# Two-layer transformer: stick-breaking attention with convolution, then top-128 sparse attention

A Trainium2 kernel in Tile, and a series of changes to it. Each change is traced through the code, then its result is given.

The kernel runs two layers, each a mixing block followed by a gated feed-forward block, over 512 tokens of width 1024. The large matrix products run on TensorE in float32r, with weights and activations split into a high and a low part so that near-fp32 precision is kept. Most intermediate operands are views of one SBUF tile, `arena`, cut by `self.R` at offsets in KB per partition, so one byte range serves several operands in turn. The projections call `slot()` as they issue matmuls, and `after` queues side work (scores, softmax, transposes, value products) a stated number of slots later. The order of these calls fixes the order of the code, tracked dependencies order the engines by it, and in layer 1 `tc.manual_schedule(engines=L1_ORDER)` covers PE, DVE, Activation and Pool.

## The inputs

The reference program's inputs, by name, type and shape:

~~~text
x: float32 [1, 512, 1024]
norm_mix: float32 [2, 1024]
norm_ffn: float32 [2, 1024]
ev_w_in: float32 [1, 1024, 3072]
ev_conv_w: float32 [1, 3, 512]
ev_w_out: float32 [1, 1024, 1024]
od_w_in: float32 [1, 1024, 2120]
od_q_gain: float32 [1, 64]
od_k_gain: float32 [1, 64]
od_w_out: float32 [1, 1024, 1024]
rel_bias: float32 [32, 16]
ffn_w_gate: float32 [2, 1024, 2816]
ffn_w_up: float32 [2, 1024, 2816]
ffn_w_down: float32 [2, 2816, 1024]
~~~

## The kernel

This version passes the check below. Parts that the changes do not touch are left out, as marked.

~~~python
import math
from contextlib import ExitStack
import numpy as np
import concourse.bass as bass
from concourse import mybir
F32 = mybir.dt.float32
F32R = mybir.dt.float32r
ALU = mybir.AluOpType
AF = mybir.ActivationFunctionType
PSUM = bass.MemoryType.PSUM
DRAM = bass.MemoryType.DRAM
P = 128
S = 512
D = 1024
KC = D // P
TB = S // P
HID = 2816
HC = HID // P
WARM = 24
ORDER = None
RATE0, LAG0 = 0.8, 5
LAGR_FFN, LAGR_MIX = 5, 7
L1_ORDER = {mybir.EngineType.PE, mybir.EngineType.DVE, mybir.EngineType.Activation,
            mybir.EngineType.Pool}
LAG_W, LAG_KI, LAG_DOT, LAG_CH, LAG_TK, LAG_TQ, LAG_T1, LAG_N, LAG_C, LAG_LO, LAG_P, EXPS = 3, 8, 5, 4, 8, 6, 4, 8, 11, 2, 3, 1
LAG_Z = 14
LAG_K, T1P, B2, LAG_KLO, P1 = 2, 3, 'adbc', 2, 0
EARLY, SQ_ACT = 3, 0
DOT_PACE = 1
DBL_ACT, K_POOL = True, False
PACE = (4.8, 5.0, 5.3)
NORM_POOL, NORM_ACT = (1,), (3,)
Q_POOL = ((1,), (2, 3))
EPS = 1e-6
NEG = -1e30
FILL = -3e38
TAKEN = -3.4e38
ARENA_KB = 104.5
EARLY = 2
T1P = 4
LAG_K = 3
NORM_POOL = (0, 1)
NORM_ACT = (3,)
LAG_CH = 4
LAG_TQ = 5
Q_POOL = ((2,), (2, 3))
B2 = 'dbca'
LAG_N = 8
LAG_TK = 8
LAGR_FFN = 6
LAG_KLO = 1
LAG_Z = 14
LAG_W = 4
LAG_C = 11
LAG_DOT = 5
K_POOL = False
def rel_buckets():
    d = np.arange(S)
    exact = 16
    df = np.maximum(d, 1).astype(np.float32)
    large = exact + (np.log(df / np.float32(exact)).astype(np.float32)
                     / np.float32(math.log(128 / exact)) * np.float32(16)).astype(np.int32)
    b = np.where(d < exact, d, np.minimum(large, 31))
    oh = np.zeros((32, S), np.float32)
    oh[b, d] = 1.0
    return oh
class Net:
    def __init__(self, tc, I, onehot, out):
        self.tc, self.nc, self.I, self.oh, self.out = tc, tc.nc, I, onehot, out
    def R(self, off_kb, *dims):
        n = 1
        for d in dims:
            n *= d
        o = int(off_kb * 256)
        r, f = self.arena[:, o:o + n], self.arena.bitcast(F32)[:, o:o + n]
        if len(dims) == 2:
            r = r.rearrange("p (a b) -> p a b", a=dims[0])
            f = f.rearrange("p (a b) -> p a b", a=dims[0])
        elif len(dims) == 3:
            r = r.rearrange("p (a b c) -> p a b c", a=dims[0], b=dims[1])
            f = f.rearrange("p (a b c) -> p a b c", a=dims[0], b=dims[1])
        elif len(dims) == 4:
            r = r.rearrange("p (a b c d) -> p a b c d", a=dims[0], b=dims[1], c=dims[2])
            f = f.rearrange("p (a b c d) -> p a b c d", a=dims[0], b=dims[1], c=dims[2])
        return r, f
    def mm3(self, ps, wh, wl, xh, xl, first, last):
        mm = self.nc.tensor.matmul
        mm(ps, wh, xh, start=first, stop=False)
        mm(ps, wh, xl, start=False, stop=False)
        mm(ps, wl, xh, start=False, stop=last)
    def weights(self, src, kk, n, lo=None):
        if self.split_ahead:
            want, w = self.split_ahead.pop(0)
            assert want == (kk, n)
            self.after(LAG_W, self.split_next)
            return w
        return self.new_weights(src, kk, n, lo)
    def plan(self, tiles):
        self.todo, self.split_ahead = list(tiles), []
        for _ in range(2):
            self.split_next()
    def split_next(self):
        if self.todo:
            t = self.todo.pop(0)
            self.split_ahead.append((t[1:3], self.new_weights(*t)))
    def fm_tiles(self, W, col0, ncols, kc, gcols, per, pair, lo):
        tiles = []
        for b0 in range(0, ncols, gcols * pair):
            for k0 in range(0, kc, per):
                kk = min(per, kc - k0)
                for g0 in range(b0, min(b0 + gcols * pair, ncols), gcols):
                    gc = min(gcols, ncols - g0)
                    tiles.append((W[k0 * P:(k0 + kk) * P, col0 + g0:col0 + g0 + gc].rearrange(
                        "(k p) n -> p k n", p=P), kk, gc, lo))
        return tiles
    def tm_tiles(self, W, col0, kc, lo):
        return [(W[k0 * P:(k0 + 2) * P, col0:col0 + 512].rearrange("(k p) n -> p k n", p=P),
                 2, 512, lo) for k0 in range(0, kc, 2)]
    def new_weights(self, src, kk, n, lo):
        nc = self.nc
        raw = self.wraw.tile([P, kk, n], F32, name="raw", tag="raw")
        nc.sync.dma_start(raw, src)
        wh = self.wsp.tile([P, kk, n], F32R, name="wh", tag="wh")
        wl = self.wsp.tile([P, kk, n], F32R, name="wl", tag="wl")
        nc.scalar.copy(wh, raw)
        (lo or nc.vector).tensor_tensor(wl, raw, wh.bitcast(F32), op=ALU.subtract)
        return wh, wl
    def acc(self, name="acc"):
        self.turn = (self.turn + 1) % len(self.banks)
        return self.bank(self.banks[self.turn], name)
    def bank(self, tag, name):
        return self.pp.tile([P, S], F32, name=name, tag=tag, bufs=2 if tag == "z" else 1)
    def few_banks(self, few):
        self.banks = few or B2
        self.turn = -1
    def split(self, h, src, g=None, eng=None):
        nc = self.nc
        hr, hf, lr = h
        if g is None:
            nc.scalar.copy(hr, src)
            nc.vector.tensor_tensor(lr, src, hf, op=ALU.subtract)
        else:
            nc.scalar.activation(hr, src, AF.Copy, scale=g)
            nc.vector.scalar_tensor_tensor(lr, src, g, hf, op0=ALU.mult, op1=ALU.subtract)
    def proj_fm(self, W, col0, ncols, xs, evac, n0=0, lo=None, gcols=256, per=4, pair=1):
        N = S - n0
# ... lines 147 to 169 left out
    def proj_tm(self, W, col0, xs, evac, lo=None):
        ps = [self.acc() for _ in range(TB)]
        kc = len(xs)
        mm = self.nc.tensor.matmul
        for k0 in range(0, kc, 2):
            wh, wl = self.weights(
                W[k0 * P:(k0 + 2) * P, col0:col0 + 512].rearrange("(k p) n -> p k n", p=P),
                2, 512, lo)
            for tb in range(TB):
                t = slice(tb * P, (tb + 1) * P)
                for k in range(2):
                    c = k0 + k
                    h, l = xs[c]
                    mm(ps[tb], h[:, t], wh[:, k], start=c == 0, stop=False)
                    mm(ps[tb], h[:, t], wl[:, k], start=False, stop=False)
                    mm(ps[tb], l[:, t], wh[:, k], start=False, stop=c == kc - 1)
                    if c == kc - 1:
                        evac(tb, ps[tb])
                    self.slot()
    def slot(self):
        self.slots += 1
        due = sorted((e for e in self.events if e[0] <= self.slots), key=lambda e: e[:2])
        self.events = [e for e in self.events if e[0] > self.slots]
        for e in due:
            e[2]()
        for st in self.streams:
            st[2] = min(st[2] + st[1], 2.0)
            while st[2] >= 1 and self.step(st):
                st[2] -= 1
    def step(self, st):
        if not st[3]:
            return next(st[0], False)
        with self.tc.high_priority(offset=st[3]):
            return next(st[0], False)
    def after(self, n, fn, key=0):
        self.events.append((self.slots + n, key, fn))
    def stream(self, gen, rate, ahead=0):
        st = [gen, rate, 0.0, ahead]
        self.streams.append(st)
        return st
    def drain(self, st, until=None):
        while st[0].gi_frame is not None and not (until and until()):
            self.slot()
    def stats_add(self, c):
# ... lines 214 to 217 left out
        sq = self.cst.tile([P, S], F32, name="sqx", tag="sqx")
# ... lines 219 to 224 left out
    def newton(self, y, v, t, src=None):
        nc = self.nc
        nc.vector.tensor_tensor(t, y, y, op=ALU.mult)
        nc.vector.scalar_tensor_tensor(t, t, -0.5, v, op0=ALU.mult, op1=ALU.mult)
        nc.vector.scalar_tensor_tensor(y, t, 1.5, y, op0=ALU.add, op1=ALU.mult)
    def rstd_mm(self):
        nc = self.nc
        ps = self.bank("z", "pstat")
        nc.tensor.matmul(ps, self.ones, self.ssq, start=True, stop=True)
        v = self.cst.tile([P, S], F32, name="sqx", tag="sqx")
        nc.vector.tensor_scalar(v, ps, 1.0 / D, EPS, op0=ALU.mult, op1=ALU.add)
        nc.scalar.activation(self.rbc, v, AF.Abs_reciprocal_sqrt)
        self.newton(self.rbc, v, self.ssq)
        self.after(8, self.rstd_cols)
    def rstd_cols(self):
        nc = self.nc
        pc = self.bank("z", "pstat")
        for tb in range(TB):
            nc.tensor.matmul(pc[:, tb:tb + 1], self.rbc[0:1, tb * P:(tb + 1) * P],
                             self.ones[0:1, 0:1], start=True, stop=True)
        nc.vector.tensor_copy(self.rcol, pc[:, 0:TB])
    def setup(self):
        nc, I = self.nc, self.I
        cst = self.cst
        self.ones = cst.tile([P, P], F32, name="ones")
        nc.vector.memset(self.ones, 1.0)
        self.zero = cst.tile([P, 1], F32, name="zero")
        nc.vector.memset(self.zero, 0.0)
        self.ssq = cst.tile([P, S], F32, name="ssq")
# ... lines 254 to 256 left out
        self.eye = cst.tile([P, P], F32R, name="eye")
        nc.vector.tensor_copy(self.eye, one)
        self.ident = self.eye.bitcast(F32)
        self.xT = cst.tile([P, KC, S], F32, name="xT")
        self.rbc = cst.tile([P, S], F32, name="rbc")
        self.rcol = cst.tile([P, TB], F32, name="rcol")
        self.rq = cst.tile([P, 2 * TB], F32, name="rq")
        self.arena = cst.tile([P, int(ARENA_KB * 256)], F32R, name="arena")
        rows, self.rows2 = self.ssq[0:16, 0:P], self.ssq[0:32, P:2 * P]
        self.cols = cst.tile([P, 48], F32, name="cols")
# ... lines 267 to 285 left out
    def g_mix(self, layer, c):
        return self.cols[:, layer * 8 + c:layer * 8 + c + 1]
    def g_ffn(self, layer, c):
        return self.cols[:, 16 + layer * 8 + c:16 + layer * 8 + c + 1]
    def bias_table(self):
        nc, I = self.nc, self.I
        with self.tc.tile_pool(name="bt", bufs=1) as bp:
            rb = bp.tile([32, 16], F32, name="rb")
            nc.scalar.dma_start(rb, I["rel_bias"])
            oh = bp.tile([32, S], F32, name="oh")
# ... lines 296 to 298 left out
            ft = bp.tile([16, 640], F32, name="ft")
            nc.vector.memset(ft, NEG)
            nc.vector.tensor_copy(ft[:, 127:639], ps[0:16, :])
            self.F = self.dram.tile([16, 640], F32, name="F")
            nc.scalar.dma_start(self.F, ft)
    def load_x(self, xp):
        nc = self.nc
        xr = self.I["x"].rearrange("o (b p) d -> p (o b) d", p=P)
        xt = xp.tile([P, TB, D], F32, name="x_tm")
# ... lines 308 to 318 left out
    def first_rstd(self, xp):
        nc = self.nc
        xt = self.x_tm
        ss = xp.tile([P, TB], F32, name="ss")
        junk = xp.tile([P, D], F32, name="junk")
# ... lines 324 to 327 left out
        t = xp.tile([P, TB], F32, name="t4")
# ... lines 329 to 333 left out
        dg = xp.tile([P, S], F32, name="dg")
# ... lines 335 to 341 left out
    def stack(self, dsts, ps, eng=None, lag=0):
        nc = self.nc
        rows = [(slice(64 * e, 64 * e + 64), slice(64 - 64 * e, 128 - 64 * e)) for e in range(2)]
        for (r, f), (own, oth) in zip(dsts, rows):
            nc.scalar.copy(r[own], ps[own])
        def low():
            for (r, f), (own, oth) in zip(dsts, rows):
                (eng or nc.vector).tensor_tensor(r[oth], ps[own], f[own], op=ALU.subtract)
        if lag:
            self.after(lag, low, -1)
        else:
            low()
    def qk(self, z, qs, kd, kl, e, stop=True):
        own = slice(64 * e, 64 * e + 64)
        self.nc.tensor.matmul(z, qs, kd, start=True, stop=False)
        self.nc.tensor.matmul(z, qs[own], kl[own], start=False, stop=stop)
    def stick(self, heads, keys, sp, state):
        nc = self.nc
        outs = {}
        def first(h, qb, ws):
# ... lines 362 to 367 left out
            om = sp.tile([P, nk + 1], F32, name="om", tag=f"om{qb}", bufs=1)
            be = sp.tile([P, nk], F32, name="be", tag=f"be{qb}", bufs=2)
# ... lines 370 to 381 left out
        def second(h, ws):
# ... lines 383 to 385 left out
            def turn(kbs, j):
                self.turns += 1
                pt = self.bank("tb"[self.turns % 2] if state["acc"] else "t", "pt")
                wh = sp.tile([P, S], F32R, name="wth", tag="wth", bufs=4)
                wl = sp.tile([P, S], F32R, name="wtl", tag="wtl", bufs=4)
# ... lines 391 to 399 left out
            def prod(kbs, wh, wl, place):
                for kb in kbs:
                    a = slice(place[kb], place[kb] + (TB - kb) * P)
                    v = self.vs[:, kb, h]
                    nc.tensor.matmul(po[:, kb * P:], v, wh[:, a], start=kb == 0, stop=False)
                    nc.tensor.matmul(po[:, kb * P:], v, wl[:, a], start=False, stop=kb == 2)
# ... lines 406 to 418 left out
            if e == 0:
                outs[i] = sp.tile([P, S], F32, name="o", tag="o")
            tmp = sp.tile([P, S], F32, name="ptmp", tag="ptmp")
# ... lines 422 to 444 left out
    def layer0_mix(self):
        nc, I = self.nc, self.I
        W = I["ev_w_in"][0]
# ... lines 448 to 453 left out
        with self.tc.tile_pool(name="xin", bufs=1) as xp:
# ... lines 455 to 474 left out
        with self.tc.tile_pool(name="l0", bufs=1) as sp:
            def ev_v(tb, ps):
                v = ps.rearrange("p (h d) -> p h d", d=64)
                self.split((vv[:, tb, :, 0], vvf[:, tb, :, 0], vv[:, tb, :, 1]), v,
                           g=self.rcol[:, tb:tb + 1])
            def k_proj(i):
                b = 64 + 6 * i
                (kd, kdf), kl = self.R(b, 2, S), self.R(b + 4, S)[0]
                def ev_k(m, ps):
                    kt = sp.tile([P, S], F32, name="kt", tag="ct0")
                    nc.vector.tensor_tensor(kt, ps, self.rbc, op=ALU.mult)
                    for e in range(2):
                        own, oth = slice(64 * e, 64 * e + 64), slice(64 - 64 * e, 128 - 64 * e)
                        nc.scalar.copy(kd[own, e], kt[own])
                        nc.gpsimd.tensor_copy(kd[oth, e], kt[own])
                        nc.vector.tensor_tensor(kl[own], kt[own], kdf[own, e], op=ALU.subtract)
# ... lines 491 to 495 left out
            def conv_chunk(j):
                t = sp.tile([P, S], F32, name="ct", tag="ct0")
                g = sp.tile([P, S + 2], F32, name="cg", tag="cg")
                y = sp.tile([P, S], F32, name="cy", tag="cy")
                ah, ahf = self.R(48 + 4 * j, S)
                al = self.R(50 + 4 * j, S)[0]
                def ev_c(m, ps):
                    nc.vector.tensor_tensor(t, ps, self.rbc, op=ALU.mult)
                    nc.vector.tensor_tensor(t, t, self.rbc, op=ALU.mult)
                    nc.gpsimd.memset(g[:, 0:2], 0.0)
                def ev_u(m, ps):
                    nc.vector.tensor_tensor(g[:, 2:], ps, t, op=ALU.mult)
                    w = [self.cols[:, 32 + 4 * tap + j:33 + 4 * tap + j] for tap in range(3)]
                    nc.scalar.activation(y, g[:, 0:S], AF.Copy, scale=w[0])
                    nc.vector.scalar_tensor_tensor(y, g[:, 1:S + 1], w[1], y, op0=ALU.mult,
                                                   op1=ALU.add)
                    nc.vector.scalar_tensor_tensor(y, g[:, 2:S + 2], w[2], y, op0=ALU.mult,
                                                   op1=ALU.add)
                    nc.vector.tensor_tensor(y, y, self.rbc, op=ALU.mult)
                def ev_b(m, ps):
                    nc.vector.tensor_tensor(y, ps, y, op=ALU.mult)
                    self.split((ah, ahf, al), y)
                for col, ev in ((2048, ev_c), (2560, ev_u), (1536, ev_b)):
                    self.proj_fm(W, col + j * P, P, xs, ev, gcols=P, per=8)
                conv.append((ah, al))
            def more_keys():
                state["k"] += 1
            st = self.stream(self.stick(heads, keys, sp, state), RATE0)
            for i in range(4):
                keys.append(k_proj(i))
                self.after(LAG0, more_keys)
                if i == 0:
                    self.proj_tm(W, 1024, xs, ev_v)
                    self.after(LAG0, lambda: state.update(v=True))
                    self.few_banks("ad")
                    state["acc"] = True
# ... lines 532 to 537 left out
            self.residual_proj(I["ev_w_out"][0], att + conv, self.xh3,
                               lambda c: self.g_ffn(0, c), pair=2)
    def residual_proj(self, W, ins, out3, gain, scale_r=False, tmp=None, pair=1, part=False,
                      lo=None):
        nc = self.nc
        def ev(m, ps):
            if scale_r:
                t = tmp.tile([P, S], F32, name="rt", tag="ft")
                nc.vector.tensor_tensor(t, ps, self.rbc, op=ALU.mult)
                nc.vector.tensor_tensor(self.xT[:, m], self.xT[:, m], t, op=ALU.add)
            else:
                nc.vector.tensor_tensor(self.xT[:, m], self.xT[:, m], ps, op=ALU.add)
            if not part:
                self.split(out3(m), self.xT[:, m], g=gain(m))
                self.stats_add(m)
        self.proj_fm(W, 0, D, ins, ev, pair=pair, lo=lo)
        if not part:
            self.after(LAGR_MIX if scale_r else LAGR_FFN, self.rstd_mm)
    def ffn(self, layer, xs, g0):
        nc, I = self.nc, self.I
        Wg, Wu, Wd = I["ffn_w_gate"][layer], I["ffn_w_up"][layer], I["ffn_w_down"][layer]
        last = layer == 1
        with self.tc.tile_pool(name=f"ffn{layer}", bufs=2) as fp:
            extra = fp.tile([P, 8 * S], F32R, name="extra", bufs=1)
# ... lines 562 to 565 left out
            for c0 in range(0, HC, 2):
                sil = [None, None]
                def ev_g(m, ps):
                    t = fp.tile([P, S], F32, name="ft", tag="ft")
                    nc.vector.tensor_tensor(t, ps, self.rbc, op=ALU.mult)
                    s = fp.tile([P, S], F32, name="fs", tag="fs")
                    nc.scalar.activation(s, t, AF.Silu)
                    sil[m] = s
                def ev_u(m, ps):
                    p = fp.tile([P, S], F32, name="fp", tag="fp")
                    nc.vector.tensor_tensor(p, ps, sil[m], op=ALU.mult)
                    (h, hf), l = hid[c0 + m]
                    self.split((h, hf, l), p)
                self.proj_fm(Wg, c0 * P, 256, xs, ev_g)
                self.proj_fm(Wu, c0 * P, 256, xs, ev_u)
                if last and c0 < 2 * KC:
                    ps = self.bank("z", "pstat")
                    for tb in range(TB):
                        t = slice(tb * P, (tb + 1) * P)
                        nc.tensor.transpose(ps[:, t], self.xT[:, c0 // 2, t], self.ident)
                    nc.vector.tensor_copy(self.xT[:, c0 // 2], ps)
            if not last:
                self.plan(self.fm_tiles(Wd, 0, D, HC, 256, 4, 1, None) + self.l1_tiles())
                self.residual_proj(Wd, gs, self.xh3, lambda c: self.g_mix(1, c), scale_r=True,
                                   tmp=fp)
                return
            for half in range(2):
                def ev_d(tb, ps):
                    o = fp.tile([P, S], F32, name="fo", tag="fo")
                    nc.vector.scalar_tensor_tensor(
                        o.rearrange("p (c j) -> p c j", c=4), ps.rearrange("p (c j) -> p c j", c=4),
                        self.rcol[:, tb:tb + 1],
                        self.xT[:, 4 * half:4 * half + 4, tb * P:(tb + 1) * P],
                        op0=ALU.mult, op1=ALU.add)
                    eng = nc.sync if tb % 2 else nc.scalar
                    eng.dma_start(self.out[0, tb * P:(tb + 1) * P, half * 512:(half + 1) * 512], o)
                self.proj_tm(Wd, half * 512, gs, ev_d)
    def l1_tiles(self):
        nc, W, Wo = self.nc, self.I["od_w_in"][0], self.I["od_w_out"][0]
        return (self.fm_tiles(W, 2048, 72, KC, 72, KC, 1, nc.vector)
                + self.fm_tiles(W, 1536, 512, KC, 256, 4, 1, nc.vector)
                + self.tm_tiles(W, 1024, KC, nc.gpsimd) + self.tm_tiles(W, 0, KC, nc.gpsimd)
                + self.tm_tiles(W, 512, KC, nc.gpsimd)
                + self.fm_tiles(Wo[0:512], 0, D, 4, 256, 4, 1, nc.gpsimd)
                + self.fm_tiles(Wo[512:1024], 0, D, 4, 256, 4, 1, nc.vector))
    def layer1_mix(self):
        nc, I, tc = self.nc, self.I, self.tc
        W = I["od_w_in"][0]
        xs = self.xs
        lo = nc.gpsimd
        (kih, kihf), kil = self.R(32, S), self.R(34, S)[0]
        qis, qisf = self.R(36, 8, 384)
        vz, vzf = self.R(32, 4160)
        vs, vsf = self.R(32.25, TB, 4, 2, 2 * 64)
        vs, vsf = vs[:, :, :, :, 0:64], vsf[:, :, :, :, 0:64]
        (kh, khf), kl = self.R(56.5, 4, S), self.R(64.5, 4, S)[0]
        qs, qsf = self.R(72.5, 16, S)
        ah, ahf = self.R(0, KC, S)
        al = self.R(16, KC, S)[0]
        with ExitStack() as es:
            sp = es.enter_context(tc.tile_pool(name="l1", bufs=2))
            es.enter_context(tc.manual_schedule(engines=L1_ORDER))
            wide = [lambda qb=qb: sp.tile([P, 4, (qb + 1) * P], F32, name="L", tag=f"L{qb}", bufs=1)
                    for qb in range(TB)]
            score = [None] + [wide[qb]()[:, 0] for qb in (1, 2)] + [self.ssq]
            mask = [None] + [sp.tile([P, (qb + 1) * P], F32R, name=f"mask{qb}", bufs=1)
                             for qb in (1, 2, 3)]
            eye = self.eye
            wcol = sp.tile([P, 3, 8], F32, name="wcol", bufs=1)
            r2 = sp.tile([P, TB], F32, name="r2", bufs=1)
            gk = sp.tile([P, 1], F32, name="gk", bufs=1)
            nc.vector.tensor_tensor(gk, self.cols[:, 45:46], self.cols[:, 46:47], op=ALU.mult)
            Wo = I["od_w_out"][0]
            kiw = sp.tile([P, S], F32, name="kiw", tag="tmp", bufs=1)
            def ev_ki(m, ps):
                def f():
                    nc.vector.tensor_tensor(kiw[0:72], ps, self.rbc[0:72, :], op=ALU.mult)
                    for j in range(2):
                        rr = slice(64 * j, 64 * j + 64)
                        nc.scalar.copy(kih[rr], kiw[0:64, :])
                        nc.vector.tensor_tensor(kil[rr], kiw[0:64, :], kihf[0:64], op=ALU.subtract)
                self.after(LAG_KI, f)
                self.after(LAG_KI + 4, head_weights)
            def head_weights():
                pw = self.bank("z", "pstat")
                for qb in range(1, TB):
                    nc.tensor.transpose(pw[:, qb * 8:qb * 8 + 8], kiw[64:72, qb * P:(qb + 1) * P],
                                        self.ident[64:72, 64:72])
                for qb in range(1, TB):
                    nc.vector.tensor_scalar(wcol[:, qb - 1], pw[:, qb * 8:qb * 8 + 8],
                                            self.rcol[:, qb:qb + 1], 0.125 * 8 ** -0.5,
                                            op0=ALU.mult, op1=ALU.mult)
                nc.vector.tensor_tensor(r2, self.rcol, self.rcol, op=ALU.mult)
                nc.vector.tensor_scalar(r2, r2, 1.0 / 64, None, op0=ALU.mult)
            self.proj_fm(W, 2048, 72, xs, ev_ki, gcols=72, per=KC, lo=nc.vector)
            def dot(qb, h):
                nk = (qb + 1) * P
                z = self.bank("z", "z")[:, 0:nk]
                self.qk(z, qis[:, h, (qb - 1) * P:qb * P], kih[:, 0:nk], kil[:, 0:nk], h % 2)
                rl = sp.tile([P, S], F32, name="rl", tag="rb", bufs=4)[:, 0:nk]
                nc.scalar.activation(rl, z, AF.Relu)
                self.after(1, lambda: add_score(qb, h, rl), -1)
            def add_score(qb, h, rl):
                sc, w = score[qb], wcol[:, qb - 1, h:h + 1]
                if h == 0:
                    nc.vector.tensor_scalar(sc, rl, w, None, op0=ALU.mult)
                else:
                    nc.vector.scalar_tensor_tensor(sc, rl, w, sc, op0=ALU.mult, op1=ALU.add)
                if h == 7:
                    nk = (qb + 1) * P
                    d = sc[:, qb * P:nk]
                    nc.gpsimd.affine_select(out=d, in_=d, pattern=[[-1, P]],
                                            compare_op=ALU.is_ge, fill=FILL, base=0,
                                            channel_multiplier=1)
            def ev_qi(m, ps):
                self.stack([(qis[:, 2 * m + e], qisf[:, 2 * m + e]) for e in range(2)], ps)
                if m == 0:
                    dots["next"] = self.slots + LAG_DOT
                for qb in (1, 2, 3):
                    for e in range(2):
                        dots["next"] = t = max(dots["next"] + DOT_PACE, self.slots + 2)
                        self.after(int(t) - self.slots, lambda qb=qb, e=e: dot(qb, 2 * m + e))
                    dots[qb] = int(t) + 2
            dots = {}
            self.proj_fm(W, 1536, 512, xs, ev_qi, n0=P, lo=nc.vector)
            def largest(qb):
                w8[qb] = sp.tile([P, 8], F32, name=f"w8{qb}", bufs=2)
                nc.vector.max(w8[qb], score[qb])
            def take(qb, last):
                nc.vector.match_replace(out=score[qb], in_to_replace=w8[qb],
                                        in_values=score[qb], imm_value=TAKEN)
                if last:
                    nc.vector.tensor_scalar(mask[qb], score[qb], -3.2e38, NEG, op0=ALU.is_gt,
                                            op1=ALU.mult)
            w8 = {}
            for qb, pace in zip((1, 2, 3), PACE):
                for r in range(16):
                    t = dots[qb] - self.slots + int(pace * r)
                    self.after(t, lambda qb=qb: largest(qb), 5)
                    self.after(t + 1, lambda qb=qb, r=r: take(qb, r == 15), 4)
            def squares(hn, tb, ps, raw, nh):
                if tb == 0:
                    for i in "ayt":
                        hn[i] = sp.tile([P, TB, 8], F32, name="hn_" + i, bufs=1)[:, :, 0:nh]
                if nh * 64 <= SQ_ACT:
                    def part(h0):
                        junk = sp.tile([P, S], F32, name="sq", tag="tmp", bufs=1)[:, 0:64]
                        for h in range(h0, h0 + 4):
                            nc.scalar.activation(junk, raw[:, h], AF.Square,
                                                 accum_out=hn["a"][:, tb, h:h + 1])
                    for h0 in range(0, nh, 4):
                        self.after(1 + h0 // 4, lambda h0=h0: part(h0), 8)
                    return
                sq = (sp.tile([P, S], F32, name="sq", tag="tmp", bufs=1) if tb % 2 else
                      self.cst.tile([P, S], F32, name="sqx", tag="sqx"))[:, 0:nh * 64]
                nc.scalar.activation(sq, ps, AF.Square)
                self.after(1, lambda: nc.vector.tensor_reduce(
                    hn["a"][:, tb], sq.rearrange("p (h d) -> p h d", d=64),
                    axis=mybir.AxisListType.X, op=ALU.add), -1)
            def head_norm(hn, raw, dst, nh, pace):
                a, y, t = hn["a"], hn["y"], hn["t"]
                def chain():
                    nc.vector.tensor_tensor(a, a, r2.unsqueeze(2).to_broadcast([P, TB, nh]),
                                            op=ALU.mult)
                    nc.vector.tensor_scalar(a, a, EPS, None, op0=ALU.add)
                    nc.scalar.activation(y, a, AF.Abs_reciprocal_sqrt)
                def chain2():
                    self.newton(y, a, t)
                    nc.vector.tensor_tensor(y, y, self.rcol.unsqueeze(2).to_broadcast([P, TB, nh]),
                                            op=ALU.mult)
                def norm(tb):
                    nc.gpsimd.tensor_tensor(dst[tb], raw[tb],
                                            y[:, tb].unsqueeze(2).to_broadcast([P, nh, 64]),
                                            op=ALU.mult)
                self.after(2, chain, -1)
                self.after(LAG_CH, chain2, -1)
                for tb in range(TB):
                    self.after(LAG_CH + 1 + int(pace * tb), lambda tb=tb: norm(tb), 7)
                return LAG_CH + 1 + int(pace * 4)
            def turn(src, c, tag):
                pt = self.bank(tag, "pt")
                for tb in range(TB):
                    nc.tensor.transpose(pt[:, tb * P:(tb + 1) * P], src[tb][:, c * P:(c + 1) * P],
                                        self.ident)
                return pt
            def new_tiles():
                return [sp.tile([P, S], F32, name="qn", tag=f"n{tb}", bufs=1) for tb in range(TB)]
            kn, hk, h0, h1 = new_tiles(), {}, {}, {}
            def ev_kv(tb, ps):
                d = kn[tb].rearrange("p (g two d) -> p g two d", g=4, two=2)
                nc.scalar.copy(d[:, :, 1], ps[:, 0:256].rearrange("p (g d) -> p g d", d=64))
                squares(hk, tb, ps[:, 0:256], d[:, :, 1], 4)
                v = ps[:, 256:512].rearrange("p (g d) -> p g d", d=64)
                self.split((vs[:, tb, :, 0], vsf[:, tb, :, 0], vs[:, tb, :, 1]), v,
                           g=self.rcol[:, tb:tb + 1])
            self.after(LAG_Z, lambda: nc.gpsimd.memset(
                vzf.rearrange("p (n d) -> p n d", d=64)[:, ::2], 0.0))
            self.proj_tm(W, 1024, xs, ev_kv, lo=lo)
            d = [t.rearrange("p (g two d) -> p g two d", g=4, two=2) for t in kn]
            t = head_norm(hk, [t[:, :, 1] for t in d], [t[:, :, 0] for t in d], 4, 1)
            def double(tb):
                (nc.scalar.copy if DBL_ACT else nc.vector.tensor_copy)(d[tb][:, :, 1], d[tb][:, :, 0])
            def turn_k(g):
                pt = turn(kn, g, "to"[g % 2])
                if K_POOL:
                    src = sp.tile([P, S], F32, name="qt", tag="tmp", bufs=1)
                    nc.scalar.activation(src, pt, AF.Copy, scale=gk)
                    nc.scalar.copy(kh[:, g], src)
                    nc.gpsimd.tensor_tensor(kl[:, g], src, khf[:, g], op=ALU.subtract)
                    return
                nc.scalar.activation(kh[:, g], pt, AF.Copy, scale=gk)
                self.after(LAG_KLO, lambda: nc.vector.scalar_tensor_tensor(
                    kl[:, g], pt, gk, khf[:, g], op0=ALU.mult, op1=ALU.subtract), -1)
            for tb in range(TB):
                self.after(t - 3 + tb, lambda tb=tb: double(tb), -1)
            for g in range(4):
                self.after(t + LAG_TK + 2 * g, lambda g=g: turn_k(g), 2)
            def turn_q(qn, hf, c, tag):
                pt = turn(qn, c, tag)
                if c in Q_POOL[hf]:
                    src, eng = sp.tile([P, S], F32, name="qt", tag="tmp", bufs=1), nc.gpsimd
                    nc.scalar.copy(src, pt)
                else:
                    src, eng = pt, nc.vector
                self.stack([(qs[:, h], qsf[:, h]) for h in (8 * hf + 2 * c, 8 * hf + 2 * c + 1)],
                            src, eng, LAG_LO)
            q0 = [None]
            def ev_q0(tb, ps):
                if tb == 0:
                    q0[0] = new_tiles()
                nc.scalar.copy(q0[0][tb], ps)
                squares(h0, tb, ps, q0[0][tb].rearrange("p (h d) -> p h d", d=64), 8)
            self.proj_tm(W, 0, xs, ev_q0, lo=lo)
            heads = lambda ts: [t.rearrange("p (h d) -> p h d", d=64) for t in ts]
            t = head_norm(h0, heads(q0[0]), heads(q0[0]), 8, 1.7)
            for c in range(4):
                self.after(t + LAG_TQ + 2 * c, lambda c=c: turn_q(q0[0], 0, c, "to"[c % 2]), 2)
            order = [(qb, g) for g in range(4) for qb in range(TB)]
            bias, us = {}, [{} for _ in order]
            def logits(n, r):
                (qb, g), u = order[n], us[n]
                nk = (qb + 1) * P
                t = slice(qb * P, nk)
                h = 4 * g + r
                if r == 0:
                    u["mx"] = sp.tile([P, TB], F32, name="mx", bufs=3)
                    u["sm"] = sp.tile([P, TB], F32, name="sm", bufs=3)
                    u["ls"] = wide[qb]()
                if not qb:
                    bias[h] = sp.tile([P, S], F32, name="bias", tag="rb", bufs=4)
                    nc.sync.dma_start(bias[h], bass.AP(tensor=self.F.tensor,
                                                       offset=self.F.offset + h * 640,
                                                       ap=[[1, P], [1, S]]))
                z = self.bank("z", "z")[:, 0:nk]
                self.qk(z, qs[:, h, t], kh[:, g, 0:nk], kl[:, g, 0:nk], h % 2, not qb)
                if qb:
                    nc.tensor.matmul(z, eye, mask[qb], start=False, stop=True)
                nc.vector.tensor_tensor_reduce(out=u["ls"][:, r], in0=z,
                                               in1=bias[h][:, 0:nk][:, ::-1],
                                               scale=1.0, scalar=FILL, op0=ALU.add,
                                               op1=ALU.max, accum_out=u["mx"][:, r:r + 1])
            def exps(n, rs):
                ls, mx, sm = us[n]["ls"], us[n]["mx"], us[n]["sm"]
                if rs[0] == 0:
                    nc.vector.tensor_scalar(mx, mx, -1.0, None, op0=ALU.mult)
                for r in rs:
                    nc.scalar.activation(ls[:, r], ls[:, r], AF.Exp, bias=mx[:, r:r + 1],
                                         accum_out=sm[:, r:r + 1])
            def norms(n, rs):
                ls, sm = us[n]["ls"], us[n]["sm"]
                nk = (order[n][0] + 1) * P
                if rs[0] == 0:
                    nc.vector.reciprocal(sm, sm)
                for r in rs:
                    if r in NORM_POOL:
                        nc.gpsimd.tensor_tensor(ls[:, r], ls[:, r],
                                                sm[:, r:r + 1].to_broadcast([P, nk]), op=ALU.mult)
                    elif r in NORM_ACT:
                        nc.scalar.activation(ls[:, r], ls[:, r], AF.Copy, scale=sm[:, r:r + 1])
                    else:
                        nc.vector.tensor_scalar(ls[:, r], ls[:, r], sm[:, r:r + 1], None,
                                                op0=ALU.mult)
            def turn_p(n, kb):
                u = us[n]
                self.turns += 1
                pt = self.bank("tbd"[self.turns % 3], "pt")
                for r in range(4):
                    nc.tensor.transpose(pt[:, r * P:(r + 1) * P],
                                        u["ls"][:, r, kb * P:(kb + 1) * P], self.ident)
                i = self.turns % 4
                if n >= 8 and i >= 2:
                    ph, pl = (sp.tile([P, S], F32R, name="pT", tag=f"n{2 * i - 4 + j}", bufs=1)
                              for j in range(2))
                    phf = ph.bitcast(F32)
                else:
                    o = (48.25, 52.25, 8, 12)[i]
                    (ph, phf), pl = self.R(o, S), self.R(o + 2, S)[0]
                nc.scalar.copy(ph, pt)
                self.after(LAG_LO, lambda: nc.vector.tensor_tensor(pl, pt, phf, op=ALU.subtract), -1)
                u[kb] = [p.rearrange("p (c e q) -> p c e q", c=2, e=2) for p in (ph, pl)]
            def prod(n, kb):
                (qb, g), u = order[n], us[n]
                if kb == 0:
                    u["po"] = self.bank("oc"[n % 2], "po")[:, 0:256]
                o = (kb * 4 + g) * 256
                ph, pl = u[kb]
                for e in range(2):
                    vh, vl = (vz[:, c - 64 * e:c - 64 * e + 128] for c in (o + 64, o + 192))
                    self.mm3(u["po"], vh, vl, ph[:, :, e], pl[:, :, e], kb == e == 0,
                             kb == qb and e == 1)
            def keep(n):
                qb, g = order[n]
                t = slice(qb * P, (qb + 1) * P)
                c = slice(2 * g, 2 * g + 2)
                po = us[n]["po"].rearrange("p (c q) -> p c q", c=2)
                nc.scalar.copy(ah[:, c, t], po)
                self.after(LAG_K, lambda: nc.vector.tensor_tensor(
                    al[:, c, t], po, ahf[:, c, t], op=ALU.subtract), -2)
            for n, (qb, g) in enumerate(order):
                b = 4 * n + 32 - EARLY
                for r in range(4):
                    self.after(b + r, lambda n=n, r=r: logits(n, r), 0)
                for r in range(4):
                    self.after(b + 4 + r // EXPS, lambda n=n, r=r: exps(n, (r,)), 0.5)
                    self.after(b + LAG_N + r // 2, lambda n=n, r=r: norms(n, (r,)), 3)
                for kb in range(qb + 1):
                    self.after(b + LAG_C + kb, lambda n=n, kb=kb: turn_p(n, kb), 1)
                    self.after(b + LAG_C + LAG_P + kb, lambda n=n, kb=kb: prod(n, kb), 2)
                self.after(b + LAG_C + LAG_P + qb + 1, lambda n=n: keep(n), -1)
            start = self.slots + 32 - EARLY
            q1 = []
            def ev_q1(tb, ps):
                if tb == 0:
                    q1.extend(new_tiles())
                nc.scalar.copy(q1[tb], ps)
                squares(h1, tb, ps, q1[tb].rearrange("p (h d) -> p h d", d=64), 8)
            self.proj_tm(W, 512, xs, ev_q1, lo=lo)
            self.few_banks("a")
            t = head_norm(h1, heads(q1), heads(q1), 8, 1)
            for c in range(4):
                self.after(t + LAG_T1 + int(T1P * c), lambda c=c: turn_q(q1, 1, c, "a"), 4)
            while self.slots < start + 4 * 8 + LAG_C + LAG_P + 4 + P1:
                self.slot()
            out3 = [self.R(72 + 2 * c, S) + (self.R(88 + 2 * c, S)[0],) for c in range(KC)]
            half = [(ah[:, c], al[:, c]) for c in range(KC)]
            self.residual_proj(Wo[0:512], half[0:4], None, None, part=True)
            while self.slots < start + 4 * len(order) + LAG_C + LAG_P + 4:
                self.slot()
            self.few_banks(None)
            self.residual_proj(Wo[512:1024], half[4:8], lambda c: out3[c],
                               lambda c: self.g_ffn(1, c))
        self.ffn(1, [(o[0], o[2]) for o in out3], 0)
    def run(self):
        tc = self.tc
        with ExitStack() as es:
            self.cst = es.enter_context(tc.tile_pool(name="cst", bufs=1))
            self.dram = es.enter_context(tc.tile_pool(name="dram", bufs=1, space=DRAM))
            self.wraw = es.enter_context(tc.tile_pool(name="wraw", bufs=3))
            self.wsp = es.enter_context(tc.tile_pool(name="wsp", bufs=3))
            self.pp = es.enter_context(tc.tile_pool(name="pp", bufs=1, space=PSUM))
# ... lines 926 to 931 left out
            x3 = [self.R(2 * c, S) + (self.R(16 + 2 * c, S)[0],) for c in range(KC)]
            self.xh3 = lambda c: x3[c]
            self.xs = [(o[0], o[2]) for o in x3]
            self.layer0_mix()
            self.ffn(0, self.xs, 32)
            self.layer1_mix()
_INS = ['x', 'norm_mix', 'norm_ffn', 'ev_w_in', 'ev_conv_w', 'ev_w_out', 'od_w_in', 'od_q_gain',
        'od_k_gain', 'od_w_out', 'rel_bias', 'ffn_w_gate', 'ffn_w_up', 'ffn_w_down']
def kernel(**inputs):
    import concourse.bacc as _bacc
    import concourse.tile as _tile
    from concourse.bass_utils import run_bass_kernel_spmd as _run
    nc = _bacc.Bacc("TRN2", target_bir_lowering=False, num_devices=1)
    arrays, I = {}, {}
    for name in _INS:
        a = np.ascontiguousarray(inputs[name])
        arrays[f"in_{name}_dram"] = a
        I[name] = nc.dram_tensor(f"in_{name}_dram", a.shape, mybir.dt.from_np(a.dtype),
# ... lines 950 to 952 left out
    onehot = nc.dram_tensor("in_onehot_dram", oh.shape, F32, kind="ExternalInput").ap()
    out = nc.dram_tensor("out_0_dram", (1, S, D), F32, kind="ExternalOutput").ap()
# ... lines 955 to 959 left out
~~~

## The check

Each version is built for the chip and then run in the instruction-level simulator with its race detector on. The run must end, and the outputs must be finite and agree with the reference within bounds. A version can fail by a data race (a PSUM bank conflict among them), a semaphore race, a deadlock, NaN or inf, wrong values, a read of memory that it has not written, or a refusal by the build. The simulator fills memory that was never written with NaN and refuses most reads of bytes that still belong to an earlier tile. Tile gives a tile its slot at its first write; tiles of one tag take their slots in the order in which the code first writes them, while other ready work may be reordered; a deadlock over slots is found when the kernel is built.

## Change 1, to the kernel above

~~~diff
--- before.py
+++ after.py
@@ -35,7 +35,7 @@
 NEG = -1e30
 FILL = -3e38
 TAKEN = -3.4e38
-ARENA_KB = 104.5
+ARENA_KB = 104
 EARLY = 2
 T1P = 4
 LAG_K = 3
@@ -615,11 +615,10 @@
         lo = nc.gpsimd
         (kih, kihf), kil = self.R(32, S), self.R(34, S)[0]
         qis, qisf = self.R(36, 8, 384)
-        vz, vzf = self.R(32, 4160)
-        vs, vsf = self.R(32.25, TB, 4, 2, 2 * 64)
-        vs, vsf = vs[:, :, :, :, 0:64], vsf[:, :, :, :, 0:64]
-        (kh, khf), kl = self.R(56.5, 4, S), self.R(64.5, 4, S)[0]
-        qs, qsf = self.R(72.5, 16, S)
+        vs, vsf = self.R(32, TB, 4, 2 * 64)
+        vs, vsf = (v.rearrange("p t g (a d) -> p t g a d", a=2) for v in (vs, vsf))
+        (kh, khf), kl = self.R(56, 4, S), self.R(64, 4, S)[0]
+        qs, qsf = self.R(72, 16, S)
         ah, ahf = self.R(0, KC, S)
         al = self.R(16, KC, S)[0]
         with ExitStack() as es:
@@ -758,8 +757,6 @@
                 v = ps[:, 256:512].rearrange("p (g d) -> p g d", d=64)
                 self.split((vs[:, tb, :, 0], vsf[:, tb, :, 0], vs[:, tb, :, 1]), v,
                            g=self.rcol[:, tb:tb + 1])
-            self.after(LAG_Z, lambda: nc.gpsimd.memset(
-                vzf.rearrange("p (n d) -> p n d", d=64)[:, ::2], 0.0))
             self.proj_tm(W, 1024, xs, ev_kv, lo=lo)
             d = [t.rearrange("p (g two d) -> p g two d", g=4, two=2) for t in kn]
             t = head_norm(hk, [t[:, :, 1] for t in d], [t[:, :, 0] for t in d], 4, 1)
@@ -853,34 +850,42 @@
                     nc.tensor.transpose(pt[:, r * P:(r + 1) * P],
                                         u["ls"][:, r, kb * P:(kb + 1) * P], self.ident)
                 i = self.turns % 4
-                if n >= 8 and i >= 2:
-                    ph, pl = (sp.tile([P, S], F32R, name="pT", tag=f"n{2 * i - 4 + j}", bufs=1)
-                              for j in range(2))
-                    phf = ph.bitcast(F32)
-                else:
-                    o = (48.25, 52.25, 8, 12)[i]
-                    (ph, phf), pl = self.R(o, S), self.R(o + 2, S)[0]
+                o = (48, 52, 40, 44)[i]
+                (ph, phf), pl = self.R(o, S), self.R(o + 2, S)[0]
                 nc.scalar.copy(ph, pt)
                 self.after(LAG_LO, lambda: nc.vector.tensor_tensor(pl, pt, phf, op=ALU.subtract), -1)
-                u[kb] = [p.rearrange("p (c e q) -> p c e q", c=2, e=2) for p in (ph, pl)]
+                u[kb] = ph, pl
             def prod(n, kb):
                 (qb, g), u = order[n], us[n]
                 if kb == 0:
-                    u["po"] = self.bank("oc"[n % 2], "po")[:, 0:256]
-                o = (kb * 4 + g) * 256
+                    u["po"] = self.bank("oc"[n % 2], "po")
+                v = vs[:, kb, g].rearrange("p a d -> p (a d)")
                 ph, pl = u[kb]
-                for e in range(2):
-                    vh, vl = (vz[:, c - 64 * e:c - 64 * e + 128] for c in (o + 64, o + 192))
-                    self.mm3(u["po"], vh, vl, ph[:, :, e], pl[:, :, e], kb == e == 0,
-                             kb == qb and e == 1)
+                nc.tensor.matmul(u["po"], v, ph, start=kb == 0, stop=False)
+                nc.tensor.matmul(u["po"], v, pl, start=False, stop=kb == qb)
+            sums = []
             def keep(n):
                 qb, g = order[n]
                 t = slice(qb * P, (qb + 1) * P)
                 c = slice(2 * g, 2 * g + 2)
-                po = us[n]["po"].rearrange("p (c q) -> p c q", c=2)
-                nc.scalar.copy(ah[:, c, t], po)
-                self.after(LAG_K, lambda: nc.vector.tensor_tensor(
-                    al[:, c, t], po, ahf[:, c, t], op=ALU.subtract), -2)
+                po = us[n]["po"]
+                low = self.rbc[64 * (n % 2):64 * (n % 2) + 64]
+                if n == 0:
+                    sums.append(self.cst.tile([P, S], F32, name="sqx", tag="sqx"))
+                o = sums[0][:, 256 * (n % 2):256 * (n % 2) + 256].rearrange(
+                    "p (c q) -> p c q", c=2)
+                nc.scalar.copy(low, po[64:128])
+                def both():
+                    a, b = (x.rearrange("p (c e q) -> p c e q", c=2, e=2) for x in (po[0:64], low))
+                    for e in range(2):
+                        nc.vector.tensor_tensor(o[64 * e:64 * e + 64], a[:, :, e], b[:, :, e],
+                                                op=ALU.add)
+                self.after(1, both, -2)
+                def high():
+                    nc.scalar.copy(ah[:, c, t], o)
+                self.after(2, high, -2)
+                self.after(2 + LAG_K, lambda: nc.vector.tensor_tensor(
+                    al[:, c, t], o, ahf[:, c, t], op=ALU.subtract), -2)
             for n, (qb, g) in enumerate(order):
                 b = 4 * n + 32 - EARLY
                 for r in range(4):
~~~

The change drops the zero-padded `vz` view, multiplies by each `vs` block's high and low halves as one 128-wide operand, and adds the two result halves through `self.rbc` and an `sqx` tile. Two things are to be checked: whether no reader still needs the earlier contents of `self.rbc` and `sqx` when `keep` runs, and whether `qis` is fully read before `ph` and `pl` reuse its bytes.

In layer 1, `f` in `ev_ki` reads `self.rbc` 8 slots after `ev_ki`, and `rstd_cols` reads it 15 slots after layer 0's feed-forward. Both `residual_proj` calls leave `scale_r` False, and `rstd_mm`, queued by the second, rewrites `rbc` for the second `ffn`. The last `squares` tile on `sqx` is that of `tb` 2 in `ev_q1`: written at slot 29 of the `proj_tm` at 512, reduced at 30. On that count `keep(n)` stands at 4n + 45 + qb, so `both` first writes `sums[0]` at 46, when both earlier contents are dead. The halves alternate by `n % 2`: `keep(n + 2)` comes at least 6 slots after `keep(n)`, the last read of `o` 5 after it. The subtracts for n = 7 and n = 15 come at 81 and 113, one slot after the bounds of the waiting loops, 80 and 112; their chunks are the third and fourth inputs of each output projection, which calls `slot()` as it issues matmuls.

`qis` fills 36 to 48 KB; `ph` and `pl` reach 40 to 48. `ev_qi` queues 24 `dot` calls at least one slot apart, the last at most 29 slots after its projection. Two `proj_tm` calls of 32 slots follow, then 41 slots to the first `turn_p`: 105. Every read is issued first, and the tracked dependency on `arena` holds the overwrite behind it.

Verdict: it passes the check.

Result: the version passed the check.

## Change 2, to the kernel above

~~~diff
--- before.py
+++ after.py
@@ -758,8 +758,6 @@
                 v = ps[:, 256:512].rearrange("p (g d) -> p g d", d=64)
                 self.split((vs[:, tb, :, 0], vsf[:, tb, :, 0], vs[:, tb, :, 1]), v,
                            g=self.rcol[:, tb:tb + 1])
-            self.after(LAG_Z, lambda: nc.gpsimd.memset(
-                vzf.rearrange("p (n d) -> p n d", d=64)[:, ::2], 0.0))
             self.proj_tm(W, 1024, xs, ev_kv, lo=lo)
             d = [t.rearrange("p (g two d) -> p g two d", g=4, two=2) for t in kn]
             t = head_norm(hk, [t[:, :, 1] for t in d], [t[:, :, 0] for t in d], 4, 1)
~~~

The change removes the delayed `nc.gpsimd.memset` that wrote zero into every other 64-column block of `vzf`. Two things are to be checked: whether the blocks beside `vs` that `prod` reads through `vz` add nothing to `po`, and whether every byte of `vz` that `prod` reads has been written before that read.

`prod` cuts 128-column windows from `vz`: for `e` = 0 the 64 value columns and the 64 after them, for `e` = 1 the 64 before them and the value columns. A matmul computes `lhsT.T @ rhs`, as the Trainium skill's TensorE page states, so the 64 neighbouring columns feed the other head's 64 partitions of `po`. In `vz`, `ev_kv` writes only `vs[:, tb, :, 0]` and `vs[:, tb, :, 1]`, 64 columns of every 128. After the diff nothing in `layer1_mix` clears the blocks between. For `kb` = `g` = `e` = 0 the block after the high values is `kih[:, 128:192]`. Its product with `ph` is added into partitions 64 to 127.

Every byte of `vz` has been written. `kih`, `kil` and `qis` fill 32 to 48 KB on all 128 partitions, and `conv_chunk(0)` wrote 48 to 50 KB, which covers the last 64 columns. The reads therefore give finite index keys and queries, and layer 0 data in that last block, not NaN. They enter the same sums as the values, `keep` copies `po` into `ah` and `al`, and the output projection carries wrong numbers.

Verdict: it gives wrong values.

Result: the version gave wrong values.

~~~text
output 0 (1, 512, 1024): relative error 2.068e+00 (under 2e-2 is asked for); farthest at (0, 492, 595): 3740.075927734375 for -287.72222900390625
~~~

## Change 3, on top of change 1

~~~diff
--- before.py
+++ after.py
@@ -870,10 +870,7 @@
                 c = slice(2 * g, 2 * g + 2)
                 po = us[n]["po"]
                 low = self.rbc[64 * (n % 2):64 * (n % 2) + 64]
-                if n == 0:
-                    sums.append(self.cst.tile([P, S], F32, name="sqx", tag="sqx"))
-                o = sums[0][:, 256 * (n % 2):256 * (n % 2) + 256].rearrange(
-                    "p (c q) -> p c q", c=2)
+                o = sp.tile([P, 2, P], F32, name="o", bufs=1)
                 nc.scalar.copy(low, po[64:128])
                 def both():
                     a, b = (x.rearrange("p (c e q) -> p c e q", c=2, e=2) for x in (po[0:64], low))
~~~

The change replaces the two halves of one shared `sqx` tile by a new single-buffered tile `o` from the pool `sp` at each call of `keep`. Two things are to be checked: whether the last read of one `o`, the delayed subtract into `al`, is issued before `both` first writes the next, and whether `sp` still fits in SBUF with this tile.

`o` has `bufs=1`. Its first write is in `both`, on `nc.vector`, one slot after `keep(n)`; its last read is the subtract into `al`, also on `nc.vector`, `2 + LAG_K` = 5 slots after `keep(n)`. `keep(n)` is queued at 4n + 45 + qb. For n = 0 to 3 that gives 45, 50, 55 and 60, where each subtract comes before the next `both`. For n = 4, qb returns to 0 and `keep` stands at 61.

So `both` of n = 4 is issued at slot 62 and the subtract of n = 3 at slot 65. `tc.manual_schedule(engines=L1_ORDER)` includes DVE, which keeps this order. `both` of n = 4 waits for the only slot of `o`; the tile of n = 3 holds it until its subtract; that subtract stands behind `both` on DVE. The circle is closed. Behind it the two `z` banks and four `rb` tiles wait for `tensor_tensor_reduce`, and the three `raw` slots stay held.

The tile adds 1 KB per partition to `sp`; space plays no part in this wait.

Verdict: it deadlocks.

Result: the version deadlocked.

~~~text
DeadlockException: Deadlock detected!
Tile raw_6692 (needed by I-6693, InstDMACopy from kernel.py::122) is waiting for a slot of tag 'raw' (without tag= or offset=, a tile's tag is its name) of pool 'wraw' (bufs=3); all of that tag's slots are held by raw_6330, raw_6491, raw_6604.
Tile o_5941 (needed by I-5956, InstTensorTensor from kernel.py::878) is waiting for a slot of tag 'o' (without tag= or offset=, a tile's tag is its name) of pool 'l1' (bufs=1); all of that tag's slots are held by o_5928.
Tile z_5992 (needed by I-5993, InstMatmult from kernel.py::356) is waiting for a slot of tag 'z' (without tag= or offset=, a tile's tag is its name) of pool 'pp' (bufs=2); all of that tag's slots are held by z_5963, z_5982.
[cut]
~~~
